# A change to a kernel

A Trainium2 kernel in raw Bass. Each change is traced through the code before it is run; then its result is given, and at the end why.

## The inputs

From the reference program:

~~~python
D_MODEL = 1024
BATCH = 1
SEQ = 2048
DEPTH = 1
DEC_BATCH = 8
DEC_SEQ = 8
PAST_LEN = 2048
PAGE_SIZE = 128
CONV_DIM = 1024
CONV_WIDTH = 3
N_HEADS = 8
N_KV_HEADS = 2
HEAD_DIM = 128
ATT_DIM = N_HEADS * HEAD_DIM
N_IDX_HEADS = 8
IDX_DIM = 64
TOPK_MAX = 256
Q_BLOCK = 128
EPS = 1e-6
NEG_INF = -1e30
kernel_name = "gated_conv_dsa_parallel_hybrid_step"
_drawn_inputs = setup_inputs
def setup_inputs(seed: int = 0) -> dict:
    key = jax.random.key(seed)
    ks = jax.random.split(key, 24)
    f32 = jnp.float32
    n_pages = PAST_LEN // PAGE_SIZE
    n_used = DEC_BATCH * n_pages
    n_phys = n_used + max(1, n_used // 4)
    p_cols = int(sum(_proj_sizes()))
    page_table = jax.random.permutation(ks[0], n_phys)[:n_used].reshape(DEC_BATCH, n_pages).astype(jnp.int32)
    nrm = lambda k, shape, s: jax.random.normal(k, shape, f32) * s
    return {
        "x_prompt": nrm(ks[1], (BATCH, SEQ, D_MODEL), 1.0),
        "x_sample": nrm(ks[2], (DEC_BATCH, DEC_SEQ, D_MODEL), 1.0),
        "c_prompt": nrm(ks[3], (BATCH, D_MODEL), 1.0),
        "c_sample": nrm(ks[4], (DEC_BATCH, D_MODEL), 1.0),
        "cache_k": nrm(ks[5], (DEPTH, n_phys, PAGE_SIZE, N_KV_HEADS, HEAD_DIM), 1.0),
        "cache_v": nrm(ks[6], (DEPTH, n_phys, PAGE_SIZE, N_KV_HEADS, HEAD_DIM), 1.0),
        "cache_kidx": nrm(ks[7], (DEPTH, n_phys, PAGE_SIZE, IDX_DIM), 1.0),
        "state_conv": nrm(ks[8], (DEPTH, DEC_BATCH, CONV_WIDTH - 1, CONV_DIM), 1.0),
        "page_table": page_table,
        "norm_g": 1.0 + nrm(ks[9], (DEPTH, D_MODEL), 0.05),
        "w_mod": nrm(ks[10], (DEPTH, D_MODEL, 3 * D_MODEL), 0.5 * D_MODEL ** -0.5),
        "b_mod": nrm(ks[11], (DEPTH, 3 * D_MODEL), 0.02),
        "w_in": nrm(ks[12], (DEPTH, D_MODEL, p_cols), D_MODEL ** -0.5),
        "conv_w": nrm(ks[13], (DEPTH, CONV_WIDTH, CONV_DIM), CONV_WIDTH ** -0.5),
        "q_norm": 1.0 + nrm(ks[14], (DEPTH, HEAD_DIM), 0.05),
        "k_norm": 1.0 + nrm(ks[15], (DEPTH, HEAD_DIM), 0.05),
        "w_proj_a": nrm(ks[16], (DEPTH, CONV_DIM, D_MODEL), CONV_DIM ** -0.5),
        "w_proj_b": nrm(ks[17], (DEPTH, ATT_DIM, D_MODEL), ATT_DIM ** -0.5),
        "w_out": nrm(ks[18], (DEPTH, D_MODEL, D_MODEL), D_MODEL ** -0.5),
    }
def setup_inputs(seed=0):
    import zlib
    import numpy as np
    out = dict(_drawn_inputs(seed))
    spreads = {}
    factors = {'cache_k': 6.474, 'cache_v': 5.188, 'cache_kidx': 5.534, 'q_norm': 8.0}
    for name, (base, spread) in spreads.items():
        noise = np.random.default_rng([zlib.crc32(name.encode()), seed]).standard_normal(out[name].shape)
        drawn = base * np.exp(spread * noise) if base else spread * noise
        out[name] = __import__('jax').numpy.asarray(drawn.astype(out[name].dtype))
    for name, factor in factors.items():
        out[name] = (out[name] * factor).astype(out[name].dtype)
    return out
~~~

## The kernel

This version passes the check below. Parts that the changes do not touch are left out, as marked.

~~~python
from contextlib import ExitStack
import numpy as np
import concourse.bass as bass
from concourse import mybir
F32, F32R = mybir.dt.float32, mybir.dt.float32r
BF16, F16 = mybir.dt.bfloat16, mybir.dt.float16
U32, I32 = mybir.dt.uint32, mybir.dt.int32
ALU = mybir.AluOpType
ACT = mybir.ActivationFunctionType
AX_X = mybir.AxisListType.X
P = 128
D = 1024
SEQ = 2048
# ... lines 14 to 19 left out
HEADS, KV, HD = 8, 2, 128
IH, ID = 8, 64
TOPK = 256
EPS = 1e-6
NEG = -1e30
TILE = 512
TILES = SEQ // TILE
BLOCKS = TILE // P
# ... lines 28 to 37 left out
PROJ_A = [("ki", 0)] + [("qi", i) for i in range(IH // 2)] + [("q", h) for h in range(HEADS)] \
    + [("k", h) for h in range(KV)] + [("v", h) for h in range(KV)]
PROJ_B = [(n, f) for f in range(KC) for n in ("uh", "uc", "ub", "za")] \
# ... lines 41 to 44 left out
GEMMS = [(t, n, f) for t in range(TILES) for n, f in PROJ_A + PROJ_B + OUT_B + OUT_Y]
WEIGHTS = len(GEMMS) // TILES
# ... lines 47 to 53 left out
    def mark(self, *event):
        self.n += self.by
        self.values[event] = self.n
        return self.sem, self.by
    def at(self, *event):
        return self.sem, self.values[event] if self.known else 1
    def end(self):
        return self.sem, max(self.values.values(), default=1)
def program(nc, ins, outs, plan):
    known = bool(plan)
    ctx = ExitStack()
    def signal(name, by=1):
        return Signal(ctx.enter_context(nc.semaphore(name)), plan.setdefault(name, {}), known, by)
# ... lines 67 to 72 left out
        at = cursor[0]
# ... lines 74 to 76 left out
    def at(name, shape, dt, offset):
        return nc.alloc_sbuf_tensor_at(name, shape, dt, offset=offset)
# ... lines 79 to 95 left out
    XN = at("XN", [P, BLOCKS, D], F32, rB)
# ... lines 97 to 149 left out
    SS, SV, RT, R1, R2 = small(0, 4), small(4, 4), small(8, 4), small(12, 4), small(16, 4)
# ... lines 151 to 256 left out
        signal(n) for n in ("biased", "conv_t", "conv_store", "constants_v", "xs_mod"))
# ... lines 258 to 285 left out
    first_row = lambda e, kv: 64 * e + 32 * kv
# ... lines 287 to 292 stand in the diff
    q_in = [signal(f"q_in{i}", 16) for i in range(2)]
# ... lines 294 to 302 left out
    constants = signal("constants")
# ... lines 304 to 310 stand in the diff
    h_ready_at = lambda t, k: (h_ready_dve if h_low_on_dve(t, k) else h_ready).at(t, k, "P")
    w_high, w_split = signal("w_high"), signal("w_split")
    product, evac = signal("product"), signal("evac")
    aux_done, root, kt_ready, w8_ready, a_done = (
        signal(n) for n in ("aux_done", "root", "kt_ready", "w8_ready", "a_done"))
    quad_root, quad_turned, quad_done = signal("quad_root"), signal("quad_turned"), signal("quad_done")
    idx_done, relu, scored, causal, mask = (signal(n) for n in ("idx_done", "relu", "scored", "causal", "mask"))
    kx_t, kx_high, kx_split, s_idx, s_sum, s_score_t = (
        signal(n) for n in ("kx_t", "kx_high", "kx_split", "s_idx", "s_sum", "s_score_t"))
    u_ready, taps, conv, ba_high, ba_ready, gate_mul = (
        signal(n) for n in ("u_ready", "taps", "conv", "ba_high", "ba_ready", "gate_mul"))
    qk, logits, row_max, expd, p_t, p_copy_a, pv, scaled, turned, attn_z = (
        signal(n) for n in ("qk", "logits", "row_max", "expd", "p_t", "p_copy_a", "pv", "scaled", "turned", "attn_z"))
# ... lines 324 to 334 left out
        signal(n) for n in ("s_bx_copy", "s_kt", "s_kt_act", "s_kt_dve", "s_qk", "s_row_max", "s_exp", "s_pt",
                            "s_pt_copy", "s_scaled", "s_pv", "s_turned", "s_attn", "s_logits"))
    s_kt_copy = lambda u, c, g: (s_kt_act if g % 2 == 0 else s_kt_dve).at(u, c, g)
    q_scratch = nc.dram_tensor("q_scratch", [TILES, P, HEADS, TILE], F32).ap()
    gb_scratch = nc.dram_tensor("gb_scratch", [TILES, KC, P, TILE], F32).ap()
    ma_scratch = nc.dram_tensor("ma_scratch", [TILES, KC, P, TILE], F32).ap()
    vl_scratch = nc.dram_tensor("vl_scratch", [P, SEQ // P, KV * HD], F32).ap()
    w_scratch = nc.dram_tensor("w_scratch", [WEIGHTS, P, 2 * KC * P], F32).ap()
# ... lines 343 to 355 left out
    PT_USES = [(t, u, c) for t in range(TILES) for u, (b, pr) in enumerate(UNITS) for c in range((BLOCKS * t + b + 2) // 2)]
# ... lines 357 to 364 left out
        before = p_use(t, u, c) - 3
# ... lines 366 to 368 left out
    index_blocks = lambda t: [b for b in range(BLOCKS) if width(BLOCKS * t + b) > TOPK]
    shared_block = lambda t: BLOCKS - 1 if t == TILES - 1 else None
    SEARCH_AFTER = {4 + 3 * (step // 2) + step % 2: step for step in range(STEPS)}
    mask_after = lambda t, i: i - (len(PROJ_B) - (4 if t == TILES - 1 else 6))
    NORMED = {"P": [i for i, (n, f) in enumerate(PROJ_A) if n == "k"],
              "S": [i for i, (n, f) in enumerate(PROJ_A) if n in ("k", "q")]}
    STAGED = {"P": [i for i, (n, f) in enumerate(PROJ_A) if n != "q"], "S": list(range(len(PROJ_A)))}
    STAGES = {"P": 4, "S": 8}
    stage = lambda i, p: (AS if p == "P" else sAS)[:, STAGED[p].index(i) % STAGES[p], :]
    quads = lambda i: [PROJ_A[i][1] // 4] if PROJ_A[i][0] == "q" and PROJ_A[i][1] % 4 == 3 else []
    SHARES = [{"q": 10, "k": 5, "v": 9}.get(n, 0) for n, f in PROJ_A]
    def index_share(t, i):
        units = [(b, h, c, n) for b in index_blocks(t) for h in range(IH) for c, n in pieces(width(BLOCKS * t + b))]
        m = len(units)
        return units[m * sum(SHARES[:i]) // sum(SHARES):m * sum(SHARES[:i + 1]) // sum(SHARES)]
    s3 = lambda ap: ap.rearrange("p (s t) -> p s t", s=NSEQ)
# ... lines 385 to 390 stand in the diff
    def _(sp):
        def load_w(j):
            if j >= len(GEMMS):
                return
            if j >= 3:
                sp.wait_ge(*product.at(j - 3, last_part(GEMMS[j - 3][0])))
                if j - 3 < WEIGHTS:
                    sp.wait_ge(*w_out[j % 3].at(j - 3))
            if j < WEIGHTS:
                sp.dma_start(WR[j % 3][:, :, :], weights(*GEMMS[j])).then_inc(*w_in_[j % 3].mark(j))
            else:
                i = j % WEIGHTS
                if j < 2 * WEIGHTS:
# ... lines 404 to 406 left out
        def store_w(j):
            if j < WEIGHTS:
# ... lines 409 to 417 left out
        def load_x(t):
            if t:
# ... lines 420 to 423 left out
                sp.dma_start(XN[:, :, :], ins["x_prompt"][0, t * TILE:(t + 1) * TILE].rearrange("(b p) d -> p b d", p=P)
                             ).then_inc(*x_in.mark(t, "P"))
            else:
                for b in range(BLOCKS):
                    sp.dma_start(XN[:, b, :], ins["x_prompt"][0, b * P:(b + 1) * P]).then_inc(*x_blk[b].mark())
# ... lines 429 to 444 left out
        def store_a(t, i):
            n, f = PROJ_A[i]
            r = slice(t * TILE, (t + 1) * TILE)
            if n == "ki":
                sp.wait_ge(*a_done.at(t, i, "P"))
                sp.dma_start(outs["kidx_prompt"][0, 0, r].rearrange("(b p) d -> p b d", p=P), KIO[:, :, :]
                             ).then_inc(*ki_out.mark(t))
            if n == "k":
                sp.wait_ge(*a_done.at(t, i, "P"))
                sp.dma_start(outs["k_prompt"][0, 0, r, f].rearrange("(b p) d -> p b d", p=P), KO[f][:, :, :]
                             ).then_inc(*k_out.mark(t, f))
            if n == "v":
                sp.wait_ge(*a_done.at(t, i, "P"))
                src = VO[f][:, :].rearrange("p (b d) -> p b d", b=BLOCKS) if t else V[:, 0:BLOCKS, f * HD:(f + 1) * HD]
                sp.dma_start(outs["v_prompt"][0, 0, r, f].rearrange("(b p) d -> p b d", p=P), src).then_inc(*v_out.mark(t, f))
            if n == "q":
                sp.wait_ge(*evac.at(t * WEIGHTS + i, "P"))
                sp.dma_start(q_scratch[t, :, f], QO[f % 2][:, :]).then_inc(*q_out[f % 2].mark(t, f))
            if t == 0 and n in ("k", "v") and f == 1:
                sp.wait_ge(*a_done.at(t, i, "S"))
                name, src = ("k_sample", sKO) if n == "k" else ("v_sample", sV)
                sp.dma_start(outs[name][0].rearrange("s t h d -> (s t) (h d)"), src[:, :]).then_inc(*s_out.mark(n))
            if t == 0 and n == "ki":
                sp.wait_ge(*a_done.at(t, i, "S"))
                sp.dma_start(outs["kidx_sample"][0].rearrange("s t d -> (s t) d"), sKIO[:, :]).then_inc(*s_out.mark(n))
# ... lines 470 to 476 left out
        def load_vl(t, h):
            sp.wait_ge(*product.at(WEIGHTS * t + len(PROJ_A) + len(PROJ_B) - 2 + h, "P"))
# ... lines 479 to 481 left out
        def load_q(t, u):
# ... lines 483 to 485 left out
            elif u == 0:
# ... lines 487 to 499 left out
        for t in range(TILES):
            first = t * (len(GEMMS) // TILES)
            for i in range(len(PROJ_A)):
                load_w(first + i + 3)
                store_w(first + i + 2)
                if i and PROJ_A[i - 1][0] == "q":
# ... lines 506 to 513 stand in the diff
                if t and h >= 0 and BLOCKS * (t + 1) > 8 * h:
# ... lines 515 to 520 stand in the diff
                    store_w(j + 2)
                if i == len(PROJ_B) - 4:
# ... lines 523 to 545 left out
            else:
                sp.wait_ge(*pv.at(t, len(UNITS) - 1))
                for h in range(2):
                    if BLOCKS * (t + 1) > 8 * h:
                        load_w(first + len(PROJ_A) + len(PROJ_B) + 1 + h)
            sp.wait_ge(*(k_whole.at(t) if t + 1 < TILES else qk.at(t, len(UNITS) - 1)))
            load_gate(t, 0)
            load_gate(t, 1)
            if t + 1 < TILES:
                load_x(t + 1)
            j = first + len(PROJ_A) + len(PROJ_B)
# ... lines 557 to 595 left out
    def _(act):
        def link(ins_):
            ins_.then_inc(*act_step.mark(act_step.n))
            act.wait_ge(act_step.sem, act_step.n)
        def split_high(j):
            if j < WEIGHTS:
                act.wait_ge(*w_in_[j % 3].at(j))
                act.activation(WH[j % 3][:, :, :], WR[j % 3][:, :, :], ACT.Copy).then_inc(*w_high.mark(j))
# ... lines 604 to 615 left out
        def norm(t):
            if t:
                act.wait_ge(*x_in.at(t, "P"))
            for b in range(BLOCKS - 1):
                if t == 0:
                    act.wait_ge(*x_blk[b].at())
                link(act.activation(JUNK[:, 0:D], XN[:, b, :], ACT.Square, accum_out=SS[:, b:b + 1]))
# ... lines 623 to 625 left out
            act.activation(JUNK[:, 0:D], XN[:, b, :], ACT.Square, accum_out=SS[:, b:b + 1]).then_inc(*sumsq.mark(t, "P"))
            if t == 0:
                act.wait_ge(*sumsq.at(t, "P"))
                act.wait_ge(*x_in.at(t, "S"))
# ... lines 630 to 637 stand in the diff
                    act.wait_ge(*mod_ready.at("AM", k // 4))
                act.wait_ge(*x_t.at(t, k))
                if k >= len(HIN[t]):
                    act.wait_ge(*h_ready_at(t, k - len(HIN[t])))
                elif t:
                    act.wait_ge(*mg_ready_at(t - 1, KC - 2 + k, "P"))
                act.activation(h_in(t, k), ps[bank("x_t", t, k)][:, :], ACT.Identity,
                               bias=MOD[:, k, 0:1], scale=AM[:, k, 0:1]).then_inc(*x_mod.mark(t, k))
        def evac_a(t, i, j):
            n, f = PROJ_A[i]
            for p in parts(t):
# ... lines 649 to 653 left out
                if n == "q" and p == "P":
                    if t or f >= 2:
                        act.wait_ge(*(q_out[f % 2].at(t, f - 2) if f >= 2 else q_out[f % 2].at(t - 1, HEADS - 2 + f)))
                    act.activation(paired(t, QO[f % 2][:, :]), src, ACT.Copy, scale=COL[:, 56:57])
                    if f >= 4:
                        act.wait_ge(*aux_done.at(t, "quad", f // 4 - 1))
                    elif t and f == 0:
# ... lines 661 to 663 left out
                    continue
# ... lines 665 to 667 left out
                if i in NORMED[p]:
                    act.activation(paired(t, stage(i, p)), src, ACT.Copy)
# ... lines 670 to 674 left out
                else:
                    act.activation(paired(t, stage(i, p)), src, ACT.Copy).then_inc(*evac.mark(j, p))
# ... lines 677 to 715 left out
        def branch_high(f):
            for p in parts(t):
                act.wait_ge(*conv.at(t, f, p))
                if f == 0 and p == "P":
# ... lines 720 to 723 left out
                    act.wait_ge(*a_done.at(t, len(PROJ_A) - 1, last_part(t)))
                x = (T if p == "P" else sT)[0][:, :]
                act.activation(part(t, "BA", 0, f, p), paired(t, x), ACT.Copy).then_inc(*ba_high.mark(t, f, p))
        def evac_b(t, i, j):
            n, f = PROJ_B[i]
            for p in parts(t):
# ... lines 730 to 733 left out
                if n == "uh":
                    if f:
                        act.wait_ge(*conv.at(t, f - 1, p))
                    elif p == "P":
                        act.wait_ge(*scored.at(relus[0] - 1))
                    dst = tt[1][:, :]
                elif n == "uc":
                    dst = tt[2][:, :]
                elif n == "ub":
                    dst = tt[3][:, :]
                elif n == "za":
                    dst, func = tt[4][:, :], ACT.Silu
                elif n == "ga":
# ... lines 747 to 751 left out
                elif n == "pa":
# ... lines 753 to 755 left out
                elif n == "zb":
# ... lines 757 to 760 left out
        def duplicate(s):
            if s < NSEQ:
# ... lines 763 to 765 left out
                act.activation(sKX[s % 2][:, :, :].rearrange("p i (c d) -> p i c d", c=2),
                               sKR[s % 2][:, :, :].unsqueeze(2).to_broadcast([P, RUN, 2, ID]), ACT.Copy).then_inc(*kx_dup.mark(s))
        def sample_keys(i):
            if i % 2 == 0 and i < SAMPLE_ITEMS:
                duplicate(i // 2 + 1)
            for s, c in sample_groups(i):
                n = 4 * s + c
                act.wait_ge(*kx_t.at(s, c))
# ... lines 774 to 781 stand in the diff
                    ins_ = act.activation(by_slot(sSC[:, 0:PAST])[:, 4 * c:4 * c + 4, :], src.rearrange("t (i q) -> t i q", i=4), ACT.Copy)
                else:
                    ins_ = act.activation(sSC[:, PAST:PAST + NS], src[:, 0:NS], ACT.Copy)
                ins_.then_inc(*s_bx_copy.mark("sc", c))
        def block_mask(t, b):
# ... lines 787 to 795 stand in the diff
            act.wait_ge(*mid_set.at(t, step))
            if step:
# ... lines 798 to 806 stand in the diff
                    dst, src = sBIAS[c][:, :], sSC[:, PAST:PAST + NS]
                act.activation(dst, src, ACT.Copy, scale=-NEG).then_inc(*biased.mark(0, "S", c))
        def sample_keys_copy(u, c, g):
# ... lines 810 to 812 left out
            elif u:
                act.wait_ge(*s_qk.at(u - 1, c + 2))
            elif c == 0:
# ... lines 816 to 818 left out
            act.activation(sKPT[key_slot(c, g)][:, :], ps[bank("s_kt", u, c, g)][:, :], ACT.Copy
# ... lines 820 to 825 left out
        def sample_turned(u, c):
            act.wait_ge(*s_pt.at(u, c))
            src = ps[bank("s_pt", u, c)]
            if c < 4:
                ins_ = act.activation(sPT[c][:, :, :], src[:, :].rearrange("p (a b) -> p a b", a=4), ACT.Copy)
            else:
# ... lines 832 to 834 left out
                ins_ = act.activation(sPTN[:, :], src[0:NS, 0:P], ACT.Copy)
            ins_.then_inc(*s_pt_copy.mark(u, c))
# ... lines 837 to 843 stand in the diff
                    sample_turned(u - 1, 4)
# ... lines 845 to 854 left out
                if s == len(UNITS) + LEAD:
                    act.wait_ge(*s_attn.at(PAIRS[-1]))
                    act.activation(sample_part("BB", 0), sBB[:, :, :].rearrange("p k (e x) -> p k e x", e=2), ACT.Copy
# ... lines 858 to 868 left out
                elif c < 3 and u - 1 in PAIRS:
# ... lines 870 to 876 left out
        def key_high(t, f):
# ... lines 878 to 880 left out
            act.activation(KHIGH[:, kv, cols], KT[:, kv, cols], ACT.Copy).then_inc(*k_high.mark(t, f))
        def query_high(t, u):
            act.wait_ge(*q_in[u % 2].at(t, u))
            act.activation(QHIGH[u % 2][:, :, :], QU[u % 2][:, :, :], ACT.Copy).then_inc(*q_high.mark(t, u))
# ... lines 885 to 891 left out
        def copy_p(t, u, c):
# ... lines 893 to 900 left out
            act.activation((PTH if t else PT[t])[slot][:, 0:m], src, ACT.Copy).then_inc(*p_copy_a.mark(t, u, c))
# ... lines 902 to 912 left out
        def attn_high(t, ks):
            for k in ks:
# ... lines 915 to 917 left out
                act.activation(part(t, "BB", 0, k, "P"), paired(t, BBT[t][:, k, :]), ACT.Copy).then_inc(*bb_high.mark(t, k, "P"))
        def evac_c(t, n, f, j):
            for p in parts(t):
                src = product_of(j, p)
                act.wait_ge(*product.at(j, p))
                if n == "pb":
                    if f >= 2:
                        act.wait_ge(*mg_ready_at(t, f - 2, p))
                    act.activation(paired(t, (T if p == "P" else sT)[3 + f % 2][:, :]), src, ACT.Copy).then_inc(*evac.mark(j, p))
                elif p == "P":
                    if f >= 2:
                        act.wait_ge(*y_t.at(t, f - 2, p))
                    act.activation(paired(t, T[1 + f % 2][:, :]), src, ACT.Copy, scale=MOD[:, 16 + f, 0:1]).then_inc(*evac.mark(j, p))
                else:
                    if f >= 2:
                        act.wait_ge(*y_t.at(t, f - 2, p))
                    act.activation(paired(t, sYT[f % 2][:, :]), src, ACT.Copy).then_inc(*evac.mark(j, p))
# ... lines 935 to 939 left out
        for t in range(TILES):
            j = len(GEMMS) // TILES * t
            for i in range(len(PROJ_A)):
# ... lines 943 to 948 left out
            root_a(t, len(PROJ_A) - 1)
            if t == 0:
                duplicate(0)
            for i in range(len(PROJ_B)):
                if i == len(PROJ_B) - 1:
# ... lines 954 to 957 left out
                n, f = PROJ_B[i]
# ... lines 959 to 965 left out
                for quarter in key_quarters(n, f):
# ... lines 967 to 981 stand in the diff
            attn_high(t, range(KC - 2, KC))
# ... lines 983 to 990 stand in the diff
                evac_c(t, "wo", f, j)
                if t + 1 < TILES:
                    modulate(t + 1, [f])
                j += 1
            if t == 0:
                act.wait_ge(*conv_t.at("S"))
                for h in range(2):
                    ins_ = act.activation(sCO[:, h * TILE:(h + 1) * TILE], ps[bank("conv", "S", h)][0:2 * NSEQ, :], ACT.Copy)
                ins_.then_inc(*conv_store.mark("S"))
        act.wait_ge(*conv_t.at("P"))
        for h in range(2):
            ins_ = act.activation(CO[:, h * TILE:(h + 1) * TILE], ps[bank("conv", "P", h)][0:2, :], ACT.Copy)
        ins_.then_inc(*conv_store.mark("P"))
    @block.tensor
    def _(pe):
# ... lines 1006 to 1046 left out
        def turn_sample():
            pe.wait_ge(*xnorm.at(0, "S"))
            banks["x_t", 0, "S"] = 4
            claim(4)
            for k in range(KC):
                ins_ = turn(ps[4][:, k * NS:(k + 1) * NS], sXN[:, k * P:(k + 1) * P])
# ... lines 1053 to 1059 stand in the diff
                ins_ = turn(ps[b][:, blk * P:(blk + 1) * P], XN[:, blk, k * P:(k + 1) * P])
            ins_.then_inc(*x_t.mark(t, k))
# ... lines 1062 to 1064 left out
        def products(j, between=(), steps=range(KC)):
# ... lines 1066 to 1075 left out
            for k in steps:
                for p in parts(t):
                    if (n, f) == PROJ_A[0]:
                        pe.wait_ge(*(h_ready_at(t, k) if p == "P" else h_ready.at(t, p, k // 4)))
                    elif f == 0 and n in ("pa", "pb", "wo"):
# ... lines 1081 to 1095 left out
        def after_a(t, i, j):
            n, f = PROJ_A[i]
            for p in parts(t):
                m, blocks = (TILE, BLOCKS) if p == "P" else (NS, 1)
                rows = m // blocks
                if n == "q" and p == "P":
                    for g in quads(i):
                        pe.wait_ge(*evac.at(j, p))
                        b = aux("quad", t, g)
                        for x in range(4):
                            ins_ = mm(ps[b][32 * x:32 * x + 32, :], ones[:, 0:32], QSQ[x][:, :])
                        ins_.then_inc(*aux_done.mark(t, "quad", g))
                        freed[b] = quad_root.at(t, g)
                    continue
                src = stage(i, p)
                pe.wait_ge(*evac.at(j, p))
                if i in NORMED[p]:
                    b = aux("aux", t, i, p)
                    q = NORMED[p].index(i)
                    mm(ps[b][:, 0:m], ones[:, :], (SQ if p == "P" else sSQ)[q % 2][:, :]).then_inc(*aux_done.mark(t, i, p))
                    freed[b] = root.at(t, i, p)
                elif n == "v":
                    b = aux("aux", t, i, p)
                    for blk in range(blocks):
                        ins_ = turn(ps[b][0:rows, blk * P:(blk + 1) * P], src[:, blk * rows:(blk + 1) * rows])
                    ins_.then_inc(*aux_done.mark(t, i, p))
                    freed[b] = a_done.at(t, i, p)
                elif n == "ki":
                    b = aux("aux", t, i, p)
                    for blk in range(blocks):
                        turn(ps[b][0:rows, blk * ID:(blk + 1) * ID], src[0:ID, blk * rows:(blk + 1) * rows])
                    if p == "P":
                        for blk in range(BLOCKS):
                            ins_ = turn(ps[b][:, 256 + 8 * blk:264 + 8 * blk], src[ID:ID + IH, blk * P:(blk + 1) * P])
                        ins_.then_inc(*aux_done.mark(t, i, p))
                        freed[b] = a_done.at(t, i, p)
                    else:
                        pe.wait_ge(*w8_ready.at(t, p))
                        b2 = aux("w_rows", t)
                        for h in range(IH):
                            ins_ = mm(ps[b2][:, h * NS:(h + 1) * NS], ident[0:IH, h:h + 1].to_broadcast([IH, P]), sW8[:, 0:NS])
                        ins_.then_inc(*aux_done.mark(t, i, p))
                        freed[b] = a_done.at(t, i, p)
                        freed[b2] = a_done.at(t, i, p)
        def turn_keys(t, i):
            n, f = PROJ_A[i]
            for g in quads(i):
                pe.wait_ge(*quad_root.at(t, g))
                b = aux("quad_t", t, g)
                for blk in range(BLOCKS):
                    ins_ = turn(ps[b][:, blk * P:(blk + 1) * P], RS[g][:, blk * P:(blk + 1) * P])
                ins_.then_inc(*quad_turned.mark(t, g))
                freed[b] = quad_done.at(t, g)
            if n != "k":
                return
            for p in parts(t):
                pe.wait_ge(*kt_ready.at(t, f, p))
                b = aux("kT", t, f, p)
                blocks, rows = (BLOCKS, P) if p == "P" else (1, NS)
                for blk in range(blocks):
                    src = KT[:, f, t * TILE + blk * P:t * TILE + (blk + 1) * P] if p == "P" else sKT[:, f, :]
                    ins_ = turn(ps[b][0:rows, blk * P:(blk + 1) * P], src)
                ins_.then_inc(*aux_done.mark(t, "kT", f, p))
                freed[b] = a_done.at(t, i, p)
        def score(t, blk, h, c, n):
            if c == 0:
                pe.wait_ge(*a_done.at(t, PROJ_A.index(("qi", h // 2)), "P"))
# ... lines 1163 to 1169 left out
        def sample_index(i):
# ... lines 1171 to 1179 left out
            if i == SAMPLE_ITEMS:
                b = aux("snew")
# ... lines 1182 to 1189 stand in the diff
                        if c < 4:
                            ins_ = turn(ps[b][0:NS, k * P:(k + 1) * P], sST[:, 4 * c + k, :])
# ... lines 1192 to 1435 left out
        def turn_out(t, u):
            acc = acc_bank(t, u)
            pe.wait_ge(*scaled.at(t, u))
# ... lines 1439 to 1488 left out
        for t in range(TILES):
            j = len(GEMMS) // TILES * t
            for i in range(len(PROJ_A)):
                if j < 2:
                    products(j, steps=SECOND_HALF)
                else:
# ... lines 1495 to 1508 stand in the diff
                        around[0] = 3
# ... lines 1510 to 1529 left out
            for f in range(KC):
# ... lines 1531 to 1533 left out
                if t + 1 < TILES:
# ... lines 1535 to 1539 left out
            if t in (0, TILES - 1):
# ... lines 1541 to 1548 left out
    def _(dve):
        def link(ins_):
            ins_.then_inc(*dve_step.mark(dve_step.n))
            dve.wait_ge(dve_step.sem, dve_step.n)
# ... lines 1553 to 1567 left out
        def page_rows():
# ... lines 1569 to 1573 left out
            link(dve.tensor_scalar(TABLEF[:, :], TABLEF[:, :], float(PER_PAGE), PIECEF[:, 0:1], ALU.mult, ALU.add))
            for c in range(4):
                ins_ = dve.tensor_scalar(QROWF[:, c, :], TABLEF[:, :], 4.0, float(c), ALU.mult, ALU.add)
# ... lines 1577 to 1579 left out
        def norm(t):
            for p in parts(t):
                if p == "P":
                    s, v, rt, r1, r2, n = SS, SV, RT, R1, R2, P
                else:
# ... lines 1585 to 1597 stand in the diff
                else:
                    ins_ = dve.tensor_scalar(sXN[:, :], sXN[:, :], r1, None, ALU.mult)
                ins_.then_inc(*xnorm.mark(t, p))
        def modulation_ready(h):
            dve.wait_ge(*mod_t.at(2 + h))
            for q in (h, 2 + h):
                ins_ = dve.tensor_tensor(MOD[:, 4 * q:4 * q + 4, :], ps[7][:, q * P:(q + 1) * P].rearrange("p (f r) -> p f r", r=32)[:, :, 0:9],
                                         COL[:, 8 + 4 * q:12 + 4 * q].unsqueeze(2).to_broadcast([P, 4, 9]), ALU.add)
            link(ins_)
            am = AM[:, 4 * h:4 * h + 4, :]
            link(dve.tensor_scalar(am, MOD[:, 8 + 4 * h:12 + 4 * h, :], 1.0, None, ALU.add))
            dve.tensor_tensor(am, am, COL[:, 4 * h:4 * h + 4].unsqueeze(2).to_broadcast([P, 4, 9]), ALU.mult
                              ).then_inc(*mod_ready.mark("AM", h))
        def modulate_sample(h):
# ... lines 1612 to 1619 left out
            dve.tensor_tensor(tmp, tmp, bc(MOD[:, 0:8, :]), ALU.add).then_inc(*xs_mod.mark(h))
# ... lines 1621 to 1623 left out
        def modulate(t, steps):
            for k in steps:
                dve.wait_ge(*x_mod.at(t, k))
                if t and k == 0:
                    dve.wait_ge(*product.at(len(GEMMS) // TILES * t - KC - 1, last_part(t - 1)))
# ... lines 1629 to 1633 left out
        def item_a(t, i, j):
            n, f = PROJ_A[i]
            for p in parts(t):
# ... lines 1637 to 1684 left out
                elif n == "v":
# ... lines 1686 to 1707 left out
        def key_quarter_normed(t, i, x):
            n, f = PROJ_A[i]
# ... lines 1710 to 1712 left out
            src, rs = stage(i, "P")[:, cols], RS[NORMED["P"].index(i) % 2][:, cols]
            link(dve.reciprocal(rs, rs))
            ins_ = dve.scalar_tensor_tensor(KT[:, f, t * TILE + x * P:t * TILE + (x + 1) * P], src, COL[:, 57:58], rs, ALU.mult, ALU.mult)
            if x == 3:
                ins_.then_inc(*kt_ready.mark(t, f, "P"))
        def turned_a(t, i):
            n, f = PROJ_A[i]
            for g in quads(i):
                dve.wait_ge(*quad_turned.at(t, g))
                dve.reciprocal(RQ[:, :, 4 * g:4 * g + 4],
                               ps[bank("quad_t", t, g)][:, :].rearrange("p (b x r) -> p b x r", b=BLOCKS, x=4)[:, :, :, 0]
                               ).then_inc(*quad_done.mark(t, g))
            if n != "k":
                return
            for p in parts(t):
                dve.wait_ge(*aux_done.at(t, "kT", f, p))
                b = bank("kT", t, f, p)
                if p == "P":
                    if t:
                        dve.wait_ge(*k_out.at(t - 1, f))
                    dve.tensor_copy(KO[f][:, :, :].rearrange("p b d -> p (b d)"), ps[b][:, :]).then_inc(*a_done.mark(t, i, p))
                else:
                    dve.tensor_copy(sKO[:, f * HD:(f + 1) * HD], ps[b][0:NS, 0:HD]).then_inc(*a_done.mark(t, i, p))
        relus = [0]
        def weigh(t, i):
            keys = t and i >= 2 and PROJ_A[i - 2][0] == "k"
            share = index_share(t, i)
            for place, (blk, h, c, n) in enumerate(share):
# ... lines 1741 to 1748 left out
                else:
                    dve.wait_ge(*scored.at(r - len(pieces(width(BLOCKS * t + blk)))))
                    dve.scalar_tensor_tensor(dst, x, w, dst, ALU.mult, ALU.add).then_inc(*scored.mark(r))
# ... lines 1752 to 1756 left out
        def sample_index():
            def weigh_pages(s, c):
# ... lines 1759 to 1764 left out
                dve.tensor_reduce(sST[:, 4 * c:4 * c + 4, s * NNEW:(s + 1) * NNEW],
                                  rl.rearrange("p (g h t) -> p g t h", g=4, h=IH), AX_X, ALU.add).then_inc(*s_sum.mark(s, c))
# ... lines 1767 to 1780 left out
            dve.tensor_reduce(sST[0:NS, NPAGES, :], PFX[0:NS, :].rearrange("p (h t) -> p t h", h=IH), AX_X, ALU.add
                              ).then_inc(*s_sum.mark("new"))
        def select(t):
            rows = [(scores(t)[:, b, 0:width(BLOCKS * t + b)], P, b, b) for b in index_blocks(t)]
# ... lines 1785 to 1794 left out
            for row, n, c, name in rows:
                ins_ = dve.tensor_reduce(ABS[0:n, c:c + 1], row, AX_X, ALU.max, apply_absolute_value=True)
# ... lines 1797 to 1802 stand in the diff
            link(dve.memset(MID[:, cs], 0.0))
            dve.wait_ge(*causal.at(t))
# ... lines 1805 to 1808 left out
            for step in range(STEPS):
                for row, n, c, name in rows:
                    if name == shared:
                        continue
                    ins_ = dve.tensor_scalar(JUNK[0:n, 0:row.shape[1]], row, MID[0:n, c:c + 1], 0.0, ALU.is_ge, ALU.add,
# ... lines 1814 to 1824 left out
                link(dve.scalar_tensor_tensor(LOW[:, cs], TAKEN[:, cs], 2.0 ** -step, LOW[:, cs], ALU.mult, ALU.add))
                if step + 1 < STEPS:
                    ins_ = dve.scalar_tensor_tensor(MID[:, cs], HI[:, cs], 2.0 ** -(step + 1), LOW[:, cs], ALU.mult, ALU.add)
# ... lines 1828 to 1834 left out
            link(dve.scalar_tensor_tensor(HI[:, cs], HI[:, cs], 2.0 ** -(STEPS - 1), LOW[:, cs], ALU.mult, ALU.add))
            link(dve.scalar_tensor_tensor(TAKEN[:, cs], TAKEN[:, cs], 1.5 * 2.0 ** -24, LOW[:, cs], ALU.mult, ALU.add))
            link(dve.tensor_tensor(HI[:, cs], HI[:, cs], TAKEN[:, cs], ALU.max))
            for row, n, c, name in rows:
                link(dve.tensor_scalar(JUNK[0:n, 0:row.shape[1]], row, HI[0:n, c:c + 1], 0.0, above(t, name), ALU.add,
                                       accum_out=CNT[0:n, c:c + 1]))
                link(dve.tensor_scalar(NEED[0:n, c:c + 1], CNT[0:n, c:c + 1], -1.0, float(TOPK), ALU.mult, ALU.add))
# ... lines 1842 to 1905 left out
        def both_attentions():
            dve.wait_ge(*gate_mul.at(0, KC - 1, "P"))
            dve.wait_ge(*evac.at(len(PROJ_A) + len(PROJ_B) - 1, "S"))
# ... lines 1909 to 1944 left out
        def mask_logits(t, u):
# ... lines 1946 to 1949 left out
            if pr == 0:
                dve.wait_ge(*(biased if blk in index_blocks(t) else causal).at(t, blk))
# ... lines 1952 to 1963 left out
        def scale(t, u):
# ... lines 1965 to 1968 left out
            ins_.then_inc(*scaled.mark(t, u))
# ... lines 1970 to 1982 left out
        def unit_sum(t, u):
            dve.wait_ge(*expd.at(t, u, 1))
            link(dve.reciprocal(RIN[:, u % 2, :], SUM[:, u % 2, :]))
            if t:
                link(dve.tensor_copy(R4R[u % 2][:, 0:2], RIN[:, u % 2, :]))
                dve.tensor_tensor(R4[u % 2][:, 2:4], RIN[:, u % 2, :], R4[u % 2][:, 0:2], ALU.subtract).then_inc(*scaled.mark(t, u))
        def attend(t):
            dve.wait_ge(*gate_mul.at(t, KC - 1, "P"))
            dve.wait_ge(*evac.at(len(GEMMS) // TILES * t + len(PROJ_A) + len(PROJ_B) - 1, last_part(t)))
# ... lines 1992 to 2027 left out
                link(dve.tensor_tensor(x, x, T[1 + f % 2][:, :] if p == "P" else sMA[:, f, :], ALU.add))
# ... lines 2029 to 2033 left out
        def residual(t, f):
            for p in parts(t):
                dve.wait_ge(*y_t.at(t, f, p))
                b = bank("y", t, f, p)
                if p == "P":
# ... lines 2039 to 2041 left out
                    dve.tensor_tensor(YO[f % 2][:, :, :].rearrange("p b d -> p (b d)"), ps[b][:, :],
                                      XR[f % 2][:, :, :].rearrange("p b d -> p (b d)"), ALU.add).then_inc(*y_sum.mark(t, f, p))
                else:
                    dve.wait_ge(*xs_in.at())
                    dve.tensor_tensor(sYO[:, f * P:(f + 1) * P], ps[b][0:NS, 0:P], sXR[:, f * P:(f + 1) * P], ALU.add
# ... lines 2047 to 2058 left out
        def gate_modulation(i):
            if i in (4, 5):
# ... lines 2061 to 2063 left out
                dve.tensor_tensor(MOD[:, f:f + 4, :], ps[bank("mod_t", q)][:, 0:P].rearrange("p (f r) -> p f r", r=32)[:, :, 0:9],
                                  COL[:, 8 + f:12 + f].unsqueeze(2).to_broadcast([P, 4, 9]), ALU.add).then_inc(*mod_ready.mark("gate", q))
# ... lines 2066 to 2076 left out
        for t in range(TILES):
            j = len(GEMMS) // TILES * t
            for i in range(len(PROJ_A)):
                if t == 0:
                    gate_modulation(i)
# ... lines 2082 to 2092 stand in the diff
                both_attentions()
            else:
# ... lines 2095 to 2098 left out
            j += len(PROJ_B)
            for f in range(KC):
                merge(t, f, j)
                if f == norm_at(t) and t + 1 < TILES:
                    norm(t + 1)
                j += 1
            for f in range(KC):
# ... lines 2106 to 2109 left out
                if t + 1 < TILES:
# ... lines 2111 to 2114 left out
    def _(pool):
        def link(ins_):
            ins_.then_inc(*pool_step.mark(pool_step.n))
            pool.wait_ge(pool_step.sem, pool_step.n)
# ... lines 2119 to 2121 left out
        pool.memset(EPSC, EPS)
        pool.iota(PIECE[:, :], [[0, 1]], base=0, channel_multiplier=1).then_inc(*constants.mark("piece"))
        pool.memset(ones[:, :], 1.0).then_inc(*constants.mark("all"))
        def split_low(j):
            if j < WEIGHTS:
# ... lines 2127 to 2197 left out
                pool.wait_ge(dve_step.sem, abs_values[t, "S"] if known else 1)
# ... lines 2199 to 2227 left out
        def value_halves(t, f):
            pool.wait_ge(*a_done.at(t, PROJ_A.index(("v", f)), "P"))
# ... lines 2230 to 2243 left out
        def diagonals(t, u):
            pool.wait_ge(*scaled.at(t, u))
# ... lines 2246 to 2265 left out
                pool.tensor_tensor(x if p == "P" else sMA[:, f, :], x, g, ALU.mult).then_inc(*gate_mul.mark(t, f, p))
# ... lines 2267 to 2387 left out
~~~

## The check

Each version is built for the chip and then run in the instruction-level simulator with its race detector on. The run must end, and the outputs must be finite and agree with the reference within bounds. A version can fail by a data race, a semaphore race, a deadlock, NaN or inf, wrong values, a read of memory that it has not written, or a refusal by the build. The simulator fills memory that was never written with NaN and refuses most reads of bytes that still belong to an earlier tile.

## Change 1, to the kernel above

~~~diff
--- before.py
+++ after.py
@@ -287,6 +287,7 @@
     by_slot = lambda row: row.rearrange("t (q i) -> t i q", i=RUN)
     SAMPLE_ITEMS = NSEQ * 4 // 2
     sample_groups = lambda i: [divmod(n, 4) for n in (2 * i, 2 * i + 1)] if 0 <= i < SAMPLE_ITEMS else []
+    SCORE_TURNS = {SAMPLE_ITEMS + 2: range(3), SAMPLE_ITEMS + 3: range(3, 5)}
     AFTER_PAGES = range(len(PROJ_A) + len(PROJ_B), len(PROJ_A) + len(PROJ_B) + 3)
     w_in_ = [signal(f"w_in{i}", 16) for i in range(3)]
     w_out = [signal(f"w_out{i}", 16) for i in range(3)]
@@ -304,7 +305,7 @@
     dve_step, pool_step, act_step = signal("dve_step"), signal("pool_step"), signal("act_step")
     silu_c, prep_t, prep_c = signal("silu_c"), signal("prep_t"), signal("prep_c")
     mod_mm, mod_row, mod_t, mod_ready = signal("mod_mm"), signal("mod_row"), signal("mod_t"), signal("mod_ready")
-    sumsq, var, root_x, xnorm = (signal(n) for n in ("sumsq", "var", "root_x", "xnorm"))
+    sumsq, norm_on_dve, norm_on_act, xnorm = (signal(n) for n in ("sumsq", "norm_on_dve", "norm_on_act", "xnorm"))
     x_t, x_mod, h_high, h_ready, h_ready_dve = (signal(n) for n in ("x_t", "x_mod", "h_high", "h_ready", "h_ready_dve"))
     x_blk = [signal(f"x_blk{b}", 16) for b in range(BLOCKS)]
     h_low_on_dve = lambda t, k: t == 0 and k % 2 == 1
@@ -385,6 +386,7 @@
     merge_low_on_dve = lambda t, f, p: t == 0 and f >= KC - 2 and p == "P"
     mg_ready_at = lambda t, f, p: merged.at(t, f, p, "low") if merge_low_on_dve(t, f, p) else mg_ready.at(t, f, p)
     norm_at = lambda t: 4 if t else 2
+    turn_after = lambda t: 3 if t else 2
     last_part = lambda t: parts(t)[-1]
     block = ctx.enter_context(nc.Block())
     @block.sync
@@ -506,8 +508,9 @@
                     store_a(t, i - 1)
                 if i >= 3 and PROJ_A[i - 3][0] != "q":
                     store_a(t, i - 3)
-            for i in range(len(PROJ_A) - 3, len(PROJ_A)):
-                store_a(t, i)
+            if t == 0:
+                for i in range(len(PROJ_A) - 3, len(PROJ_A)):
+                    store_a(t, i)
             for i in range(len(PROJ_B)):
                 j = first + len(PROJ_A) + i
                 h = i - (len(PROJ_B) - 2)
@@ -515,6 +518,9 @@
                     load_vl(t, h)
                 elif j + 3 not in AFTER_PAGES:
                     load_w(j + 3)
+                if t and i == 0:
+                    for x in range(len(PROJ_A) - 3, len(PROJ_A)):
+                        store_a(t, x)
                 if t and i in (3, 4):
                     store_vl(t, i - 3)
                 if j + 2 not in AFTER_PAGES:
@@ -630,8 +636,13 @@
                 act.activation(JUNK[0:NS, 0:D], sXN[:, :], ACT.Square, accum_out=NEED[0:NS, 0:1]).then_inc(*sumsq.mark(t, "S"))
             for p in parts(t):
                 v, r, n = (SV, RT, P) if p == "P" else (NEED[:, 1:2], NEED[:, 2:3], NS)
-                act.wait_ge(*var.at(t, p))
-                act.activation(r[0:n], v[0:n], ACT.Sqrt).then_inc(*root_x.mark(t, p))
+                act.wait_ge(*norm_on_dve.at(t, p))
+                act.activation(r[0:n], v[0:n], ACT.Sqrt).then_inc(*norm_on_act.mark(t, p))
+        def scale_x(t):
+            act.wait_ge(*norm_on_dve.at(t, "inverse"))
+            for b in range(BLOCKS):
+                ins_ = act.activation(XN[:, b, :], XN[:, b, :], ACT.Copy, scale=R1[:, b:b + 1])
+            ins_.then_inc(*norm_on_act.mark(t, "scaled"))
         def modulate(t, steps):
             for k in steps:
                 if t == 0:
@@ -774,8 +785,8 @@
                 if n >= 2:
                     act.wait_ge(*s_idx.at(*divmod(n - 2, 4)))
                 act.activation(sKPH[n % 2][:, :], ps[bank("kx", s, c)][:, :], ACT.Copy).then_inc(*kx_high.mark(s, c))
-        def sample_scores_out():
-            for c in range(5):
+        def sample_scores_out(pieces_):
+            for c in pieces_:
                 act.wait_ge(*s_score_t.at(c))
                 src = ps[bank("sst", c)][0:NS, :]
                 if c < 4:
@@ -787,9 +798,6 @@
             row = scores(t)[:, b, 0:width(BLOCKS * t + b)]
             act.wait_ge(*mask.at(t, b))
             act.activation(row, row, ACT.Copy, scale=-NEG).then_inc(*biased.mark(t, b))
-        def masks(t):
-            for b in index_blocks(t):
-                block_mask(t, b)
         def shared_count(t, step):
             b = shared_block(t)
             n = width(BLOCKS * t + b)
@@ -798,9 +806,9 @@
                 act.wait_ge(*tally.at(t, step - 1))
             act.activation(COUNTED[:, 0:n], SC[:, b, 0:n], ACT.Sign,
                            bias=MID[:, b:b + 1], scale=-1.0, accum_out=SIGNS).then_inc(*tally.mark(t, step))
-        def sample_mask():
+        def sample_mask(pieces_):
             act.wait_ge(*mask.at(0, "S"))
-            for c in range(5):
+            for c in pieces_:
                 if c < 4:
                     dst, src = sBIAS[c][:, :].rearrange("t (i q) -> t i q", i=4), by_slot(sSC[:, 0:PAST])[:, 4 * c:4 * c + 4, :]
                 else:
@@ -837,7 +845,7 @@
         def both_attentions():
             sample_keys_copy(0, 0, 0)
             sample_keys_copy(0, 0, 2)
-            sample_mask()
+            sample_mask((2, 3))
             for s in range(len(UNITS) + LEAD + 2):
                 (u, c), after, k = divmod(s, 4), divmod(s + 1, 4), s - LEAD
                 if c == 0 and u - 1 in PAIRS:
@@ -967,15 +975,16 @@
                     key_high(t, quarter)
                 if t == 0:
                     sample_keys(i)
-                    if i == SAMPLE_ITEMS + 2:
-                        sample_scores_out()
-                elif mask_after(t, i) in range(BLOCKS):
+                    if i in SCORE_TURNS:
+                        sample_scores_out(SCORE_TURNS[i])
+                    if i == len(PROJ_B) - 3:
+                        sample_mask((0, 1, 4))
+                if mask_after(t, i) in index_blocks(t):
                     block_mask(t, mask_after(t, i))
                 if shared_block(t) is not None and i in SEARCH_AFTER:
                     shared_count(t, SEARCH_AFTER[i])
                 j += 1
             if t == 0:
-                masks(t)
                 both_attentions()
             else:
                 attend(t)
@@ -983,8 +992,10 @@
             for f in range(KC):
                 split_high(j + 2)
                 evac_c(t, "pb", f, j)
-                if f == norm_at(t) and t + 1 < TILES:
+                if t + 1 < TILES and f == norm_at(t):
                     norm(t + 1)
+                if t + 1 < TILES and f == norm_at(t) + 1:
+                    scale_x(t + 1)
                 j += 1
             for f in range(KC):
                 split_high(j + 2)
@@ -1053,7 +1064,7 @@
             ins_.then_inc(*x_t.mark(0, "S"))
             freed[4] = xs_mod.at(1)
         def turn_x(t, k, b):
-            pe.wait_ge(*xnorm.at(t, "P"))
+            pe.wait_ge(*(norm_on_act.at(t, "scaled") if t else xnorm.at(t, "P")))
             banks["x_t", t, k] = b
             claim(b)
             for blk in range(BLOCKS):
@@ -1182,8 +1193,8 @@
                 mm(ps[b][:, :], sKIH[:, :], sQI[:, :, :].rearrange("p h t -> p (h t)"), True, False)
                 mm(ps[b][:, :], sKIL[:, :], sQI[:, :, :].rearrange("p h t -> p (h t)"), False, True).then_inc(*s_idx.mark("new"))
                 freed[b] = s_sum.at("new")
-            if i == SAMPLE_ITEMS + 2:
-                for c in range(5):
+            if i in SCORE_TURNS:
+                for c in SCORE_TURNS[i]:
                     b = aux("sst", c)
                     pe.wait_ge(*s_sum.at("new"))
                     for k in range(4 if c < 4 else 1):
@@ -1495,14 +1506,18 @@
                     products(j, index_share(t, i))
                 if i:
                     after_a(t, i - 1, j - 1)
-                if i >= 2:
-                    turn_keys(t, i - 2)
+                if i >= turn_after(t):
+                    turn_keys(t, i - turn_after(t))
                 if t == 0:
                     gate_modulation(i)
                 j += 1
-            after_a(t, len(PROJ_A) - 1, j - 1)
+            if t == 0:
+                after_a(t, len(PROJ_A) - 1, j - 1)
             for i in range(len(PROJ_B)):
                 products(j)
+                if t and i == 0:
+                    after_a(t, len(PROJ_A) - 1, j - 1)
+                    turn_keys(t, len(PROJ_A) - 3)
                 if t == 0:
                     sample_index(i)
                     if i == SAMPLE_ITEMS + 2:
@@ -1585,13 +1600,17 @@
                     s, v, rt, r1, r2, n = NEED[:, 0:1], NEED[:, 1:2], NEED[:, 2:3], NEED[:, 3:4], NEED[:, 4:5], NS
                 s, v, rt, r1, r2 = s[0:n], v[0:n], rt[0:n], r1[0:n], r2[0:n]
                 dve.wait_ge(*sumsq.at(t, p))
-                dve.tensor_scalar(v, s, 1.0 / D, EPS, ALU.mult, ALU.add).then_inc(*var.mark(t, p))
-                dve.wait_ge(*root_x.at(t, p))
+                dve.tensor_scalar(v, s, 1.0 / D, EPS, ALU.mult, ALU.add).then_inc(*norm_on_dve.mark(t, p))
+                dve.wait_ge(*norm_on_act.at(t, p))
                 link(dve.reciprocal(r1, rt))
                 link(dve.tensor_tensor(r2, r1, r1, ALU.mult))
                 link(dve.tensor_tensor(r2, r2, v, ALU.mult))
                 link(dve.tensor_scalar(r2, r2, -0.5, 1.5, ALU.mult, ALU.add))
-                link(dve.tensor_tensor(r1, r1, r2, ALU.mult))
+                ins_ = dve.tensor_tensor(r1, r1, r2, ALU.mult)
+                if t:
+                    ins_.then_inc(*norm_on_dve.mark(t, "inverse"))
+                    continue
+                link(ins_)
                 if p == "P":
                     for b in range(BLOCKS):
                         ins_ = dve.tensor_scalar(XN[:, b, :], XN[:, b, :], r1[:, b:b + 1], None, ALU.mult)
@@ -1797,6 +1816,9 @@
                 ins_.then_inc(*dve_step.mark(dve_step.n))
                 abs_values[t, name] = dve_step.n
             dve.wait_ge(dve_step.sem, dve_step.n)
+            if t:
+                item_a(t, len(PROJ_A) - 1, t * WEIGHTS + len(PROJ_A) - 1)
+                turned_a(t, len(PROJ_A) - 3)
             link(dve.tensor_scalar(HI[:, cs], ABS[:, cs], 1.0 + 2.0 ** -20, 1e-25, ALU.mult, ALU.add))
             link(dve.tensor_copy(RANGE[:, cs], HI[:, cs]))
             link(dve.tensor_scalar(LOW[:, cs], HI[:, cs], -1.0, None, ALU.mult))
@@ -2082,11 +2104,11 @@
                 weigh(t, i)
                 if i:
                     item_a(t, i - 1, j - 1)
-                if i >= 2:
-                    turned_a(t, i - 2)
+                if i >= turn_after(t):
+                    turned_a(t, i - turn_after(t))
                 j += 1
-            item_a(t, len(PROJ_A) - 1, j - 1)
             if t == 0:
+                item_a(t, len(PROJ_A) - 1, j - 1)
                 sample_index()
             select(t)
             if t == 0:
~~~

### Trace

1. The diff in order.
- `SCORE_TURNS`: with `SAMPLE_ITEMS = 8*4//2 = 16` it is {18: 0..2, 19: 3..4}. PE and ACT split the "sst" turns and copies by it.
- `var`, `root_x` become `norm_on_dve`, `norm_on_act`, each with an added mark ("inverse", "scaled").
- `turn_after`: 2 at t=0, 3 for t≥1. It delays `turn_keys` (PE) and `turned_a` (DVE).
- SP: for t≥1, `store_a` of items 14..16 goes after the first `load_w` of PROJ_B.
- ACT: new `scale_x` multiplies XN by R1 in place; `masks(0)` is spread over PROJ_B; `sample_mask` splits into (0,1,4) and (2,3).
- PE: `turn_x` waits for "scaled"; for t≥1, `after_a(16)` and `turn_keys(14)` follow the first PROJ_B product.
- DVE: `norm` stops at "inverse" for t≥1; `item_a(16)` and `turned_a(14)` move into `select`, after the ABS reductions.

2. Semaphore values of the norm. DVE marks (0,P)=1, (0,S)=2, (1,P)=3, (1,inverse)=4, then (2,P)=5, (2,inverse)=6. ACT marks (0,P)=1, (0,S)=2, (1,P)=3, (1,scaled)=4, and so on. Each semaphore has one incrementing engine in the printed lines. DVE's next write of R1, at t=2, follows `norm_on_act.at(2,"P")` = 5, which cannot be reached without "scaled" = 4, so ACT has finished reading R1.

3. XN in `scale_x`. Its earlier readers are ACT squares; the last one carries `sumsq`, DVE passes that before "inverse", and ACT waits for "inverse". PE reads XN only after "scaled". ACT.Copy with a [P,1] scale is already used (`scale=COL[:, 56:57]`), and the operands are fp32 in SBUF, so it is legal. The wait in `load_x` that protects XN from the next DMA is left out, but PE remains the last reader, as it was.

4. Is there a cycle around `scale_x`? At t=0 ACT runs `norm(1)` after pb f=4 and `scale_x(1)` after pb f=5. DVE runs `norm(1)` after merge 4, needs only ACT's Sqrt (before pb 5), then continues. `evac_c` at f=5 needs merge 3. No circle is visible. The place of `turn_x` in PE's loop is left out, while `modulate(t + 1, [f])` stands in the wo loop, after pb.

5. Does every delayed item still run once? PROJ_A has 17 items: ki 0, qi 1..4, q 5..12, k 13,14, v 15,16. For t≥1 the loop turns i-3 = 0..13 and 14 follows. Items 15 and 16 are v, where `turn_keys` does nothing. On PE, `after_a(t, 16, j - 1)` has j = first+17, so the index is right. DVE passes `t * WEIGHTS + 16`, the same number.

6. Deadlock around items 14 and 16. PE needs the weight of first+17, loaded by SP during A. SP's `load_w(first+20)` waits for product first+17, which PE issues before `after_a(16)`. DVE reaches `item_a(16)` after its own weighing and the ABS reductions, then PE's turn is available. The printed part of `select` before that point waits only for DVE itself. `store_a(14)` then gets its count. In `a_done` the order becomes 15, 13, 16, 14 on DVE; since the marks follow program order, each `at` is consistent.

7. The score split. PE turns 0..2 at item 18 and 3,4 at 19, and ACT copies the same pieces at the same items; names and counts agree. `sample_mask((0,1,4))` runs at L-3 and (2,3) before the attentions, five in all. `index_blocks(0)` is {2,3} (widths 384 and 512 over 256), reached at i = L-4 and L-3. The bytes under sBIAS and the mask producer are left out; nothing printed contradicts the move.

8. What did the old delay of two protect? Quads close at q h=3 (i=8) and h=7 (i=12). `turn_keys` reads `RS[g][:, blk * P:(blk + 1) * P]`, g being 0 and 1. Keys use the same list: `RS[NORMED["P"].index(i) % 2]`, with item 13 on RS[0] and 14 on RS[1]. The RS root is tied to the sum bank: `freed[b] = root.at(t, i, p)` for k and `freed[b] = quad_root.at(t, g)` for quads, so the root instruction reads the bank and fills RS before DVE's `reciprocal(rs, rs)`.

9. Quad 0, t=1: its turn moves from i=10 to 11. The first reuse of RS[0] is item 13's root, made possible by `after_a(13)` at i=14. PE issued the turn three items earlier, and the Trainium skill's TensorE page says matmuls start and complete in program order. So `aux_done(1,13,"P")` proves that quad 0's turns have finished. This one closes.

10. Quad 1, t=1: before the change its turn came at i=14, and `after_a(14)` at i=15, so `aux_done(1,14,"P")` also proved that RS[1] had been read. After the change, at i=15 PE issues `products`, then `after_a(t, 14)` with `.then_inc(*aux_done.mark(t, i, p))`, and only then `turn_keys(t, 12)`, four turns reading RS[1]. The root for item 14 can start on `aux_done(1,14,"P")` and overwrite RS[1] while those turns read it.

11. Does another line order that write? The turns signal `quad_turned.mark(t, 1)`. Its only printed waiter is DVE in `turned_a(12)`, which now also runs at i=15 and marks `quad_done`; printed users of that are PE's `freed[b]`. The quarter norms of item 14 come in `weigh(t, 16)`, after the root. `evac_a` of item 15 waits for its product, which precedes the turns. Staging slots (item 14 in slot 2) involve no quad. The body of the root function is left out, and a wait on `quad_turned` or `quad_done` there would close the gap. The old order did not need one, and no hunk adds one.

12. Ranking. The hazard of step 10 recurs for t = 1, 2, 3: a key root write and the PE's reads of RS[1], both released after one `aux_done` with no printed edge between them. Wrong query norms could follow, but the race detector would report first. The other places close on printed lines or depend on unseen ones. The forecast is a data race on RS[1], with the unseen root function as the main uncertainty.

Verdict before the run: it fails with a data race (chance of passing: 38 in 100).

### Result

The version failed with a data race.

~~~text
RaceCondition: Single-core race (core 0)
WRITE(RS1_69) without proper synchronization with prior op READ(RS1_69) which is PE instruction #7002, but this WRITE is only synchronized with PE instructions through #7001.
Prior Instruction I-15128 :  PE Matmult wait:S[relu]>=72 out=[dt.float32@ps_set+3584:[[4096, 128], [1, 128]]] in=[dt.float32@ident_118_set:[[128, 128], [1, 128]], dt.float32@RS1_69_set:[[512, 128], [1, 128]]] start_tensor_calc=True stop_tensor_calc=True is_transpose=True tile_size=(128, 128) tile_position=(0, 0) 
Current Instruction I-3880 : ACT Activation wait:S[aux_done]>=29 out=[dt.float32@RS1_69_set:[[512, 128], [1, 512]]] in=[dt.float32@ps_set+3072:[[4096, 128], [1, 512]], dt.float32@SMALL_126_set+20:[[96, 128], [1, 1]], 0.0078125, 0] func=ActivationFunctionType.Sqrt  update:S[root]++1
~~~

## Trying a fix

Step 10 of the trace found this. `aux_done` 29 is item 14's mark at t=1 (24 marks in t=0, then 25 to 29); PE #7001 is its last sum, #7002 quad 1's first turn of RS1. Quads need the old delay of two; keys keep three.

~~~diff
--- before.py
+++ after.py
@@ -387,5 +387,5 @@
     mg_ready_at = lambda t, f, p: merged.at(t, f, p, "low") if merge_low_on_dve(t, f, p) else mg_ready.at(t, f, p)
     norm_at = lambda t: 4 if t else 2
-    turn_after = lambda t: 3 if t else 2
+    turns_at = lambda t, i: [x for x in (i - 3, i - 2) if x >= 0 and x + (3 if t and PROJ_A[x][0] == "k" else 2) == i]
     last_part = lambda t: parts(t)[-1]
     block = ctx.enter_context(nc.Block())
@@ -1507,6 +1507,6 @@
                 if i:
                     after_a(t, i - 1, j - 1)
-                if i >= turn_after(t):
-                    turn_keys(t, i - turn_after(t))
+                for x in turns_at(t, i):
+                    turn_keys(t, x)
                 if t == 0:
                     gate_modulation(i)
@@ -2105,6 +2105,6 @@
                 if i:
                     item_a(t, i - 1, j - 1)
-                if i >= turn_after(t):
-                    turned_a(t, i - turn_after(t))
+                for x in turns_at(t, i):
+                    turned_a(t, x)
                 j += 1
             if t == 0:
~~~

Quad 1 is turned at i=14 again, before `after_a(14)` at i=15, so `aux_done` 29 again proves that its reads of RS1 are over. Quad 0 returns to i=10. PE and DVE use one list, so their orders match, and item 14 still turns after the loop. The main risk is a second fault that the race hid, in left-out lines around the delayed key and value items, where `a_done` marks changed order. Chance of passing: 72 in 100.

The patched version passed the check.

The pass confirms that restoring the quad delay closes this race and the check found no second fault behind it; the check runs in a simulator, not on a chip. The patch cures the fault. It gives up only the quads' extra iteration of delay; items 13 and 14 keep theirs. Only quad 1 needed the old delay: quad 0's turn at i=11 already stood ahead of `after_a(13)` at i=14, as step 9 found. The PE and DVE hunks were not tested apart, so the need for the DVE one is not proven.

## Why change 1 failed

The deciding rule is the code's, with PE completion order from the Trainium skill's TensorE page: an increment on a PE matmul or transpose proves that PE's earlier reads are done, and says nothing of the reads that PE issues after it. Before the change the quad turns stood ahead of `after_a(t, 14)`, so item 14's count also proved them done. A chip could be harmed too: the Trainium skill's page "Trainium Architecture — The Big Picture" calls unsynchronised concurrent access to the same memory a real hazard, and the turn's own wait on `relu` does not hold ACT back.

The trace in hindsight. The trace's forecast was right. Step 10 decided it: buffer, item and missing edge match the message.

Step 4 is false in part: "At t=0 ACT runs `norm(1)` after pb f=4 and `scale_x(1)` after pb f=5. DVE runs `norm(1)` after merge 4". `norm_at = lambda t: 4 if t else 2` makes these pb f=2, pb f=3 and merge 2; `evac_c` at f=3 needs merge 1, so still no cycle shows.

Steps 8, 10 and 11 rested on the left-out root function. The message settles that it writes RS1 after an `aux_done` wait, with no wait that covers the turns. Steps 3, 4, 6 and 7 rested partly on left-out lines; the patched version, which keeps those changes, met no fault there.

To carry over. When a function that serves several kinds of item is moved later, check for each kind whether its reads of a shared buffer now fall behind the same engine's increment that releases the buffer's next writer, and if they do, whether another wait orders that writer after them.
